# Prologue order, PSUM bank assignment of the token projections, half-height level-64 scores, and a later mix matmul in the head loop

A Trainium2 kernel in raw Bass, reviewed for correctness before it was run.

## The reference

~~~python
import jax, jax.numpy as jnp
from jax import lax
import numpy as np
D_MODEL = 1024
BATCH = 1
SEQ = 2048
DEPTH = 1
CHUNK = 64
GM_BLOCK = 128
GM_HEADS = 4
GM_HEAD_DIM = 128
GM_DIM = GM_HEADS * GM_HEAD_DIM
HG_HEADS = 4
HG_DK = 128
HG_DV = 128
HG_FDIM = HG_HEADS * HG_DK
HG_IDIM = HG_HEADS * HG_DV
N_BRANCH = 2
D_FF = 2816
CONV_W = 3
EPS = 1e-6
TINY = 1e-30
LB_MAX = 0.999
IN_SIZES = (GM_DIM, GM_DIM, HG_FDIM, HG_FDIM, HG_IDIM, HG_IDIM, N_BRANCH * D_MODEL)
IN_COLS = 2 * GM_DIM + 2 * HG_FDIM + 2 * HG_IDIM + N_BRANCH * D_MODEL
kernel_name = "hybrid_gmlp_hgrn2_convffn_trunk"
def _split_cols(z, sizes):
    outs, start = [], 0
    for s in sizes:
        outs.append(z[..., start:start + s])
        start += s
    return outs
def _rmsnorm(x, g):
    xf = x.astype(jnp.float32)
    r = lax.rsqrt(jnp.mean(xf * xf, axis=-1, keepdims=True) + EPS)
    return (xf * r).astype(x.dtype) * g
def _layernorm(x, g, b):
    xf = x.astype(jnp.float32)
    mu = jnp.mean(xf, axis=-1, keepdims=True)
    var = jnp.mean(jnp.square(xf - mu), axis=-1, keepdims=True)
    return ((xf - mu) * lax.rsqrt(var + EPS)).astype(x.dtype) * g + b
def _gmlp_branch(u, v, ln_g, ln_b, ws, bs):
    B, S, _ = v.shape
    nb = S // GM_BLOCK
    v = _layernorm(v, ln_g, ln_b)
    vb = v.reshape(B, nb, GM_BLOCK, GM_HEADS, GM_HEAD_DIM)
    pos = jnp.arange(GM_BLOCK) // CHUNK
    mask = pos[:, None] >= pos[None, :]
    w = jnp.where(mask[None], ws, 0.0).astype(v.dtype)
    mixed = jnp.einsum('hij,bnjhd->bnihd', w, vb) + bs.T[None, None, :, :, None]
    return u * mixed.reshape(B, S, GM_DIM)
def _hgrn2_chunk_step(state, inp):
    q, k, g, v = inp
    C = q.shape[2]
    G = jnp.cumsum(g, axis=2)
    causal = jnp.tril(jnp.ones((C, C), dtype=bool))[None, None, :, :, None]
    diff = G[:, :, :, None, :] - G[:, :, None, :, :]
    decay = jnp.where(causal, jnp.exp(jnp.minimum(diff, 0.0)), 0.0)
    A = jnp.einsum('bhid,bhijd,bhjd->bhij', q, decay, k)
    o = jnp.einsum('bhij,bhje->bhie', A, v) + jnp.einsum('bhid,bhde->bhie', q * jnp.exp(G), state)
    G_last = G[:, :, -1:, :]
    state = jnp.exp(G_last[:, :, 0, :])[..., None] * state + \
        jnp.einsum('bhjd,bhje->bhde', k * jnp.exp(G_last - G), v)
    return state, o
def _hgrn2_branch(q, f, i, og, lb, norm_g):
    B, S, _ = q.shape
    nc = S // CHUNK
    out_dtype = i.dtype
    qf = jax.nn.silu(q.astype(jnp.float32))
    ff = f.astype(jnp.float32)
    lb = jnp.clip(lb.astype(jnp.float32), 0.0, LB_MAX)
    forget = lb + (1.0 - lb) * jax.nn.sigmoid(ff)
    g_log = jnp.log(jnp.maximum(forget, TINY))
    k = (1.0 - lb) * jax.nn.sigmoid(-ff)
    vf = i.astype(jnp.float32)
    def to_chunks(t, d):
        return t.reshape(B, nc, CHUNK, HG_HEADS, d).transpose(1, 0, 3, 2, 4)
    xs = (to_chunks(qf, HG_DK), to_chunks(k, HG_DK), to_chunks(g_log, HG_DK), to_chunks(vf, HG_DV))
    s0 = jnp.zeros((B, HG_HEADS, HG_DK, HG_DV), jnp.float32)
    _, o = lax.scan(_hgrn2_chunk_step, s0, xs)
    o = o.transpose(1, 0, 3, 2, 4).reshape(B, S, HG_HEADS, HG_DV).astype(out_dtype)
    o = _rmsnorm(o, norm_g) * jax.nn.silu(og.reshape(B, S, HG_HEADS, HG_DV))
    return o.reshape(B, S, HG_IDIM)
def _conv_ffn(h, w_up, conv_w, conv_b, w_down):
    S = h.shape[1]
    z = h @ w_up
    zp = jnp.pad(z, ((0, 0), (CONV_W - 1, 0), (0, 0)))
    zc = conv_b + sum(zp[:, t:t + S, :] * conv_w[t] for t in range(CONV_W))
    gate, val = zc[..., :D_FF], zc[..., D_FF:]
    return (jax.nn.silu(gate) * val) @ w_down
def setup_inputs(seed: int = 0) -> dict:
    key = jax.random.key(seed)
    ks = jax.random.split(key, 20)
    f32 = jnp.float32
    def nrm(k, shape, scale):
        return jax.random.normal(k, shape, f32) * scale
    return {
        "x": nrm(ks[0], (BATCH, SEQ, D_MODEL), 1.0),
        "mix_norm": 1.0 + nrm(ks[1], (DEPTH, D_MODEL), 0.05),
        "w_in": nrm(ks[2], (DEPTH, D_MODEL, IN_COLS), D_MODEL ** -0.5),
        "gm_ln_g": 1.0 + nrm(ks[3], (DEPTH, GM_DIM), 0.05),
        "gm_ln_b": nrm(ks[4], (DEPTH, GM_DIM), 0.02),
        "gm_ws": nrm(ks[5], (DEPTH, GM_HEADS, GM_BLOCK, GM_BLOCK), GM_BLOCK ** -0.5),
        "gm_bs": 1.0 + nrm(ks[6], (DEPTH, GM_HEADS, GM_BLOCK), 0.1),
        "hg_lb_logits": nrm(ks[7], (DEPTH, HG_FDIM), 0.5),
        "hg_norm_g": 1.0 + nrm(ks[8], (DEPTH, HG_DV), 0.05),
        "w_br_gm": nrm(ks[9], (DEPTH, GM_DIM, D_MODEL), GM_DIM ** -0.5),
        "w_br_hg": nrm(ks[10], (DEPTH, HG_IDIM, D_MODEL), HG_IDIM ** -0.5),
        "w_out": nrm(ks[11], (DEPTH, D_MODEL, D_MODEL), D_MODEL ** -0.5),
        "ffn_norm": 1.0 + nrm(ks[12], (DEPTH, D_MODEL), 0.05),
        "w_up": nrm(ks[13], (DEPTH, D_MODEL, 2 * D_FF), D_MODEL ** -0.5),
        "conv_w": nrm(ks[14], (DEPTH, CONV_W, 2 * D_FF), CONV_W ** -0.5),
        "conv_b": nrm(ks[15], (DEPTH, 2 * D_FF), 0.02),
        "w_down": nrm(ks[16], (DEPTH, D_FF, D_MODEL), D_FF ** -0.5),
        "final_norm": 1.0 + nrm(ks[17], (D_MODEL,), 0.05),
    }
def reference(x, mix_norm, w_in, gm_ln_g, gm_ln_b, gm_ws, gm_bs, hg_lb_logits, hg_norm_g,
              w_br_gm, w_br_hg, w_out, ffn_norm, w_up, conv_w, conv_b, w_down, final_norm):
    p = jax.nn.softmax(hg_lb_logits.astype(jnp.float32), axis=0)
    lower_bounds = jnp.cumsum(p, axis=0) - p[0:1]
    for l in range(DEPTH):
        h = _rmsnorm(x, mix_norm[l])
        z = h @ w_in[l]
        u, v, q, f, i, og, gates = _split_cols(z, IN_SIZES)
        a = _gmlp_branch(jax.nn.gelu(u, approximate=False), jax.nn.gelu(v, approximate=False),
                         gm_ln_g[l], gm_ln_b[l], gm_ws[l], gm_bs[l])
        b = _hgrn2_branch(q, f, i, og, lower_bounds[l], hg_norm_g[l])
        gate_a, gate_b = gates[..., :D_MODEL], gates[..., D_MODEL:]
        y = jax.nn.sigmoid(gate_a) * (a @ w_br_gm[l]) + jax.nn.sigmoid(gate_b) * (b @ w_br_hg[l])
        x = x + y @ w_out[l]
        h = _rmsnorm(x, ffn_norm[l])
        x = x + _conv_ffn(h, w_up[l], conv_w[l], conv_b[l], w_down[l])
    return _rmsnorm(x, final_norm)
_drawn_inputs = setup_inputs
def setup_inputs(seed=0):
    import zlib
    import numpy as np
    out = dict(_drawn_inputs(seed))
    spreads = {}
    factors = {'gm_ln_g': 4.112,
     'gm_ln_b': 8.0,
     'hg_norm_g': 3.474,
     'conv_b': 4.232,
     'gm_bs': 2.955,
     'ffn_norm': 2.711}
    for name, (base, spread) in spreads.items():
        noise = np.random.default_rng([zlib.crc32(name.encode()), seed]).standard_normal(out[name].shape)
        drawn = base * np.exp(spread * noise) if base else spread * noise
        out[name] = __import__('jax').numpy.asarray(drawn.astype(out[name].dtype))
    for name, factor in factors.items():
        out[name] = (out[name] * factor).astype(out[name].dtype)
    return out
~~~

## The kernel before

This version passed the check below.

Parts that the change does not touch are left out, as marked.

~~~python
import concourse.bass as bass
from concourse import mybir
F32 = mybir.dt.float32
F32R = mybir.dt.float32r
U32 = mybir.dt.uint32
ACT = mybir.ActivationFunctionType
ALU = mybir.AluOpType
P = 128
D = 1024
SEQ = 2048
TT = 512
NT = SEQ // TT
NC = TT // P
KD = D // P
NH = 4
FF = 2816
KF = FF // P
EPS = 1e-6
TINY = 1e-30
LB_MAX = 0.999
LEVELS = [1, 2, 4, 8, 16, 32, 64]
GM_CHUNK = 64
U_TOK = 0
U_HEAD = U_TOK + KD
U_MIX = U_HEAD + 6 * NH
U_OUT = U_MIX + 2 * KD
U_UP = U_OUT + KD
U_DOWN = U_UP + 2 * KF
UNITS = U_DOWN + 3 * KD
DOWN_SPLIT = [0, 8, 15, KF]
B_TOK = 1
B_HEAD = B_TOK + 1
B_MIX = B_HEAD + 3 * NH
B_OUT = B_MIX + KD // 2
B_UP = B_OUT + KD // 2
B_DOWN = B_UP + KF
B_TILE = B_DOWN + KD // 2 - B_TOK
C_MIXN, C_FFNN, C_FINN = 0, KD, 2 * KD
C_LB = 3 * KD
C_LNG = C_LB + NH
C_HGN = C_LNG + NH
C_CW = C_HGN + 1
C_CB = C_CW + 3 * 2 * KF
N_PAR = C_CB + 2 * KF
class Steps:
# ... lines 46 to 53 left out
    def before(self, turn):
        return self.sem, turn * len(self.names) + self.head_start
def halves(ap, s):
    v = ap.rearrange("p (n two s) -> p n two s", two=2, s=s)
    return v[:, :, 0, :], v[:, :, 1, :]
def blocks(ap, s):
    return ap.rearrange("p (n s) -> p n s", s=s)
def spread(ap, s):
    return ap.unsqueeze(2).broadcast_to([P, ap.shape[1], s])
def build(nc, x_t, w_units, par, masks_in, ident_in, gm_wt, ln_b, gm_bs, out):
# ... lines 64 to 77 left out
    BLK = TT * 4
# ... lines 79 to 139 left out
    SLOT = BLK + 64
# ... lines 141 to 160 left out
    bank = [nc.alloc_psum_tensor(f"bank{i}", [P, TT], F32) for i in range(8)]
    def sem(name):
        return nc.alloc_semaphore(name)
    par_in, consts_in, masks_here, res_in, out_sent = sem("par_in"), sem("consts_in"), sem("masks_here"), sem("res_in"), sem("out_sent")
    ident_here = sem("ident_here")
    x_next_in = [sem("x_next_in0"), sem("x_next_in1")]
    raw_in = [sem("raw_in0"), sem("raw_in1")]
    hi_made, lo_made, unit_done = sem("hi_made"), sem("lo_made"), sem("unit_done")
    evac = [sem("evac0"), sem("evac1")]
    N_CONST = 16 * 3
    tok_act = Steps(sem("tok_act"), ["i2", "i3"] + [f"v{c}" for c in range(NC)])
    head_act = Steps(sem("head_act"), ["i_head", "sig_f", "sig_q", "sig_og", "k_tok", "o_sq", "o_rms"])
    head_pe = Steps(sem("head_pe"), ["s1", "diag", "k_tok", "s64_32", "s16_8", "s4_2", "mix", "update", "o", "o_sum"])
    names = ["forget", "floor", "qp1"]
    for s in LEVELS:
        names += [f"qr{s}", f"qp{2 * s}", f"kl{2 * s}", f"kr{2 * s}", f"t{2 * s}"]
    head_dve = Steps(sem("head_dve"), ["k"] + names + [f"vh{c}" for c in range(NC)]
                     + ["m1", "m0", "m64", "m32", "m16", "m8", "m4", "m2", "st0", "st1", "st2", "st3", "st4",
                        "mix", "a", "a_hi", "a_lo", "inv", "unit", "b", "b_hi", "b_lo"])
    ln_dve = Steps(sem("ln_dve"), [f"bn{c}" for c in range(NC)] + [f"ag{c}" for c in range(NC)] + ["inv"])
    ln_act = Steps(sem("ln_act"), ["std"])
    mix_dve = Steps(sem("mix_dve"), [f"{n}{j}" for j in range(2) for n in ("b", "a", "y", "y_hi", "y_lo")], 1)
# ... lines 183 to 211 left out
    level_place = {1: (3, 0), 64: (5, 0), 32: (5, 1), 16: (6, 0), 8: (6, 1), 4: (7, 0), 2: (7, 1)}
    def level_out(s):
        b, half = level_place[s]
        return bank[b][:, half * TT // 2:(half + 1) * TT // 2]
# ... lines 216 to 218 left out
    def _(sp):
        def load(unit, slot):
            sp.dma_start(raw[slot][:, :, :], w_units[unit]).then_inc(raw_in[slot], 16)
        def stream(t, first, last):
            with sp.Fori(0, (last - first) // 2) as i:
                for j in range(2):
                    sp.wait_ge(lo_made, t * UNITS + i * 2 + (first + j + 1))
                    load(i * 2 + (first + j + 2), j)
        def load_x(tile):
            for j in range(2):
                part = slice(j * KD // 2, (j + 1) * KD // 2)
                sp.dma_start(x_in[:, part, :], x_t[tile, :, part, :]).then_inc(x_next_in[j], 16)
        load_x(0)
        sp.dma_start(params[:, :], par).then_inc(par_in, 16)
        sp.dma_start(ident[:, :], ident_in).then_inc(ident_here, 16)
        load(0, 0)
        load(1, 1)
        for a, b in ((gm_w[:, :, :], gm_wt), (lnb_row[:, :], ln_b.broadcast_to([P, NH * P])),
                     (bs_row[:, :], gm_bs.broadcast_to([P, NH * P]))):
            sp.dma_start(a, b).then_inc(consts_in, 16)
        sp.dma_start(masks[:, :], masks_in).then_inc(masks_here, 16)
        with sp.Fori(0, NT) as t:
            stream(t, 0, 6)
            sp.wait_ge(*fin_dve.before(t + 1))
            sp.dma_start(out[t], res[:, :, :]).then_inc(out_sent, 16)
            stream(t, 6, U_MIX + 10)
            sp.wait_ge(*mix_dve.at("a1", t * (KD // 2) + 1))
            sp.dma_start(res[:, :, :], x_t[t]).then_inc(res_in, 16)
            stream(t, U_MIX + 10, U_DOWN + 4)
            sp.wait_ge(unit_done, t * UNITS + U_DOWN)
            load_x(t + 1)
            stream(t, U_DOWN + 4, UNITS)
        for c in range(0, KD, 2):
            sp.wait_ge(*fin_dve.at(f"o{c + 1}", NT))
            sp.dma_start(out[NT, :, c:c + 2, :], res[:, c:c + 2, :]).then_inc(out_sent, 16)
        sp.wait_ge(out_sent, 16 * (NT + KD // 2))
    @block.gpsimd
    def _(po):
# ... lines 257 to 261 left out
        po.wait_ge(pro_pool, 4)
        po.memset(gm_w[GM_CHUNK:P, :, 0:GM_CHUNK], 0.0).then_inc(pro_pool, 1)
        po.wait_ge(pro_pool, 5)
        with po.Fori(0, (NT * UNITS + 2) // 2) as i:
# ... lines 266 to 270 left out
    def _(act):
        def weights_hi(t, u, i=0):
            slot = u % 2
            act.wait_ge(unit_done, t * UNITS + i + (u + 1))
            act.wait_ge(raw_in[slot], t * (8 * UNITS) + i * 8 + 16 * (u // 2 + 2))
            act.activation(w_hi[slot][:, :, :], raw[slot][:, :, :], ACT.Copy).then_inc(hi_made, 1)
        def pre_square(turn, c):
            if c % (KD // 2) == 0:
                act.wait_ge(x_next_in[c // (KD // 2)], turn * 16 + 16)
            if c >= 2:
                act.wait_ge(*pre_dve.before(turn * KD + c - 1))
            act.activation(h_f32[c % 2][:, :], x_in[:, c, :], ACT.Square).then_inc(*pre_act.did("sq"))
        def norm_rms(turn):
            act.wait_ge(*norm_pe.at("ssq", turn))
            act.activation(tok_n[:, 0, :], bank[6][:, 0:NC], ACT.Sqrt, bias=eps[:, 0:1],
                           scale=1.0 / D).then_inc(*norm_act.did("rms"))
        def norm_hi(turn, a, b):
            for c in range(a, b):
                act.wait_ge(*norm_dve.at(f"f{c}", turn))
                act.activation(h_hi[:, c, :], h_f32[c % 2][:, :], ACT.Copy).then_inc(*norm_act.did(f"hi{c}"))
        for c in range(KD):
            pre_square(0, c)
        for j in range(2):
            act.sem_inc(evac[j], 1)
            act.wait_ge(raw_in[j], 16)
            act.activation(w_hi[j][:, :, :], raw[j][:, :, :], ACT.Copy).then_inc(hi_made, 1)
        act.wait_ge(pro_dve, 1)
        norm_rms(0)
        norm_hi(0, 0, KD)
        act.wait_ge(pro_dve, 2)
        act.activation(lower[:, 1, :], lower[:, 0, :], ACT.Exp).then_inc(pro_act, 1)
        act.wait_ge(pro_pool, 4)
        act.wait_ge(pro_dve, 8)
        def final_rms(turn):
            act.wait_ge(*fin_pe.at("ssq", turn))
            act.activation(tok_r[:, 0, :], bank[4][:, 0:NC], ACT.Sqrt, bias=eps[:, 0:1],
                           scale=1.0 / D).then_inc(*fin_act.did("rms"))
        with act.Fori(0, NT) as t:
            for u in range(4):
                weights_hi(t, U_TOK + u)
                if u == 0:
                    final_rms(t)
            for c in range(2):
                act.activation(i_tok[:, c, :], bank[c][:, :], ACT.Copy).then_inc(evac[c], 1)
            for c in range(2, NC):
                act.activation(i_tok[:, c, :], bank[c][:, :], ACT.Copy).then_inc(*tok_act.did(f"i{c}"))
            for u in range(4, 8):
                weights_hi(t, U_TOK + u)
            for c in range(NC):
                act.activation(v_tok[:, c, :], bank[4 + c][:, :], ACT.Gelu).then_inc(*tok_act.did(f"v{c}"))
            act.wait_ge(*ln_dve.at(f"ag{NC - 1}", t))
            act.activation(spreads[:, 0, :], moments[:, :, 1], ACT.Sqrt, bias=eps[:, 0:1]).then_inc(*ln_act.did("std"))
            act.wait_ge(out_sent, t * 16 + 16)
            with act.Fori(0, NH) as h:
                it = t * NH + h
                u = h * 6
                act.activation(blocks(i_head[:, :], P), i_tok[:, :, bass.ts(h, P)],
                               ACT.Copy).then_inc(*head_act.did("i_head"))
                weights_hi(t, U_HEAD, u)
                act.activation(sig_f[:, :], bank[0][:, :], ACT.Sigmoid).then_inc(*head_act.did("sig_f"))
                act.activation(sig_nf[:, :], bank[0][:, :], ACT.Sigmoid, scale=-1.0).then_inc(evac[0], 1)
                weights_hi(t, U_HEAD + 1, u)
                act.activation(sig_q[:, :], bank[1][:, :], ACT.Sigmoid).then_inc(*head_act.did("sig_q"))
                weights_hi(t, U_HEAD + 2, u)
                act.activation(gate_a_head[:, h, :], bank[0][:, :], ACT.Sigmoid).then_inc(evac[0], 1)
                weights_hi(t, U_HEAD + 3, u)
                act.activation(sig_og[:, :], bank[1][:, :], ACT.Sigmoid).then_inc(*head_act.did("sig_og"))
                weights_hi(t, U_HEAD + 4, u)
                act.activation(gate_b_head[:, h, :], bank[0][:, :], ACT.Sigmoid).then_inc(evac[0], 1)
                act.wait_ge(*head_pe.at("k_tok", it))
                act.activation(k_tok[:, :], bank[2][:, :], ACT.Copy).then_inc(*head_act.did("k_tok"))
                weights_hi(t, U_HEAD + 5, u)
                act.activation(u_act[:, h, :], bank[1][:, :], ACT.Gelu).then_inc(evac[1], 1)
                act.wait_ge(*head_pe.at("o", it))
                act.activation(head_o[:, :], bank[4][:, :], ACT.Square).then_inc(*head_act.did("o_sq"))
                act.wait_ge(*head_pe.at("o_sum", it))
                act.activation(head_o[:, :], bank[5][:, :], ACT.Sqrt, bias=eps[:, 0:1],
                               scale=1.0 / P).then_inc(*head_act.did("o_rms"))
            for p in range(KD // 2):
                weights_hi(t, U_MIX + 4 * p)
                act.activation(gate_a[NH + p], bank[0][:, :], ACT.Sigmoid).then_inc(evac[0], 1)
                weights_hi(t, U_MIX + 4 * p + 1)
                act.activation(gate_b[NH + p], bank[1][:, :], ACT.Sigmoid).then_inc(evac[1], 1)
                for j in range(2):
                    weights_hi(t, U_MIX + 4 * p + 2 + j)
            with act.Fori(0, KD // 2) as p:
                it = t * (KD // 2) + p
                for j in range(2):
                    weights_hi(t, U_OUT + j, p * 2)
                    act.wait_ge(evac[j], t * B_TILE + p + (B_OUT + 1))
                    if j == 0:
                        act.wait_ge(*out_dve.before(it))
# ... lines 363 to 366 left out
                    act.wait_ge(*out_dve.at(f"f{j}", it))
                    act.activation(h_hi[:, p * 2 + j, :], h_f32[j][:, :], ACT.Copy).then_inc(*out_act.did(f"hi{j}"))
            weights_hi(t, U_UP)
            act.wait_ge(*ffn_pe.at("ssq", t))
            act.activation(tok_f[:, 0, :], bank[4][:, 0:NC], ACT.Sqrt, bias=eps[:, 0:1],
                           scale=1.0 / D).then_inc(*ffn_act.did("rms"))
            act.wait_ge(*ffn_pe.at("spread", t))
            act.activation(rms_inv[:, :], bank[5][:, :], ACT.Copy).then_inc(*ffn_act.did("inv"))
            weights_hi(t, U_UP + 1)
            act.wait_ge(*up_dve.at("e0", t * KF))
# ... lines 377 to 382 left out
            for p in range(KD // 2):
                for j in range(2):
# ... lines 385 to 393 left out
                    c = 2 * p + j
                    act.wait_ge(evac[j], t * B_TILE + (B_DOWN + p + 1))
                    act.wait_ge(*res_dve.before(t * KD + c))
                    act.activation(sq_r[:, :], res[:, c, :], ACT.Square).then_inc(*res_act.did("sq"))
        final_rms(NT)
    @block.vector
    def _(dve):
        def inverse(tok, diag, steps, turn):
            dve.reciprocal(tok[:, 1, :], tok[:, 0, :]).then_inc(*steps.did("inv"))
            dve.wait_ge(*steps.at("inv", turn))
            dve.tensor_tensor(blocks(diag[:, :], P), ident[:, :].unsqueeze(1).broadcast_to([P, NC, P]),
                              spread(tok[:, 1, :], P), ALU.mult).then_inc(*steps.did("diag"))
        def pre_sum(turn, c):
            dve.wait_ge(*pre_act.at("sq", turn * KD + c))
            dve.wait_ge(*pre_dve.before(turn * KD + c))
            dve.tensor_tensor(sum_n[:, :], sum_n[:, :], h_f32[c % 2][:, :], ALU.add).then_inc(*pre_dve.did("sum"))
        def norm_inv(turn):
            dve.wait_ge(*norm_act.at("rms", turn))
            inverse(tok_n, diag_n, norm_dve, turn)
        def norm_parts(turn, src, col, a, b):
            def whole(c):
                if c == 0:
                    dve.wait_ge(*norm_pe.at("spread", turn))
                else:
                    dve.wait_ge(*norm_dve.at(f"lo{c - 2}" if c > 1 else "diag", turn))
                dve.scalar_tensor_tensor(out=h_f32[c % 2][:, :], in0=src[:, c, :], scalar=par_col(col + c),
                                         in1=bank[7][:, :], op0=ALU.mult, op1=ALU.mult).then_inc(*norm_dve.did(f"f{c}"))
# ... lines 421 to 425 left out
                dve.wait_ge(*norm_act.at(f"hi{c}", turn))
                dve.tensor_tensor(h_lo[:, c, :], h_f32[c % 2][:, :], h_hi[:, c, :].bitcast(F32),
                                  ALU.subtract).then_inc(*norm_dve.did(f"lo{c}"))
        for steps in (mix_dve, out_dve, res_dve, pre_dve, up_dve, fin_dve):
            dve.sem_inc(steps.sem, steps.head_start)
        dve.memset(sum_n[:, :], 0.0)
        dve.memset(ones[:, :], 1.0)
        dve.memset(eps[:, :], EPS).then_inc(pro_dve, 1)
        dve.wait_ge(pro_dve, 1)
        for c in range(KD):
            pre_sum(0, c)
        dve.wait_ge(ident_here, 16)
        dve.wait_ge(par_in, 16)
        norm_inv(0)
        norm_parts(0, x_in, C_MIXN, 0, KD)
        lb = par_col(C_LB, NH)
        dve.tensor_tensor(lower[:, 0, :], lb, lb, ALU.subtract).then_inc(pro_dve, 1)
        dve.wait_ge(pro_act, 1)
        dve.reciprocal(lower[:, 2, :], lower[:, 1, :]).then_inc(pro_dve, 1)
        dve.wait_ge(pro_dve, 3)
        dve.tensor_tensor(lower[:, 3, :], lower[:, 1, :], lower[:, 2, :], ALU.mult).then_inc(pro_dve, 1)
        dve.wait_ge(pro_dve, 4)
        dve.tensor_tensor(lower[:, 1, :], lower[:, 3, :], lower[:, 3, :], ALU.subtract).then_inc(pro_dve, 1)
        dve.wait_ge(pro_dve, 5)
        dve.tensor_scalar(lower[:, 2, :], lower[:, 1, :], 0.0, LB_MAX, ALU.max, ALU.min).then_inc(pro_dve, 1)
        dve.wait_ge(pro_dve, 6)
        dve.tensor_scalar(lower[:, 3, :], lower[:, 2, :], -1.0, 1.0, ALU.mult, ALU.add).then_inc(pro_dve, 1)
        dve.wait_ge(consts_in, N_CONST)
        dve.wait_ge(pro_pe, 1)
        dve.tensor_tensor(gm_b[:, :, :], blocks(bank[4][:, :], P), blocks(bs_row[:, :], P), ALU.add).then_inc(pro_dve, 1)
        dve.wait_ge(pro_pool, 4)
        dve.wait_ge(masks_here, 16)
        dve.wait_ge(pro_dve, 8)
        def final_out(turn):
            dve.wait_ge(*fin_act.at("rms", turn))
            inverse(tok_r, diag_r, fin_dve, turn)
            dve.wait_ge(*fin_pe.at("spread", turn))
            for c in range(KD):
                dve.scalar_tensor_tensor(out=res[:, c, :], in0=res[:, c, :], scalar=par_col(C_FINN + c),
                                         in1=bank[5][:, :], op0=ALU.mult,
                                         op1=ALU.mult).then_inc(*fin_dve.did(f"o{c}"))
        with dve.Fori(0, NT) as t:
            dve.memset(scores[:, :], 0.0).then_inc(*zero_dve.did("scores"))
            final_out(t)
            for c in range(NC):
                dve.wait_ge(*tok_act.at(f"v{c}", t))
                dve.bn_stats(out=stats[:, c, :], in_=v_tok[:, c, :]).then_inc(*ln_dve.did(f"bn{c}"))
            dve.wait_ge(*ln_dve.at(f"bn{NC - 1}", t))
# ... lines 474 to 478 left out
            with dve.Fori(0, NH) as h:
# ... lines 480 to 482 left out
                def then(name):
                    dve.wait_ge(*head_dve.at(name, it))
                dve.wait_ge(evac[0], used + 1)
                dve.tensor_scalar(kp[1][:, :], sig_nf[:, :], keep, None, ALU.mult).then_inc(*head_dve.did("k"))
                dve.wait_ge(*head_act.at("sig_f", it))
                dve.tensor_scalar(total[1][:, :], sig_f[:, :], keep, lower[:, 2, bass.ds(h, 1)], ALU.mult,
                                  ALU.add).then_inc(*head_dve.did("forget"))
                then("forget")
                dve.tensor_scalar(total[1][:, :], total[1][:, :], TINY, None, ALU.max).then_inc(*head_dve.did("floor"))
                dve.wait_ge(*head_act.at("sig_q", it))
                dve.tensor_tensor(q0[:, :], sig_q[:, :], bank[1][:, :], ALU.mult).then_inc(evac[1], 1)
                then("floor")
                dve.wait_ge(evac[1], used + 1)
                dve.tensor_tensor(qp[:, :], q0[:, :], total[1][:, :], ALU.mult).then_inc(*head_dve.did("qp1"))
                for s in LEVELS:
# ... lines 498 to 502 left out
                    t_l, t_r = t_l[:, :, 0], t_r[:, :, 0]
                    dve.tensor_copy(blocks(q_right[s][:, :], s), q_r).then_inc(*head_dve.did(f"qr{s}"))
                    then(f"qr{s}")
                    dve.tensor_tensor(q_r, blocks(q_right[s][:, :], s), spread(t_l, s),
# ... lines 507 to 510 left out
                dve.wait_ge(*head_act.at("sig_og", it))
                dve.tensor_tensor(og_act[:, :], sig_og[:, :], bank[1][:, :], ALU.mult).then_inc(evac[1], 1)
                dve.wait_ge(*ln_dve.at("inv", t))
                for c in range(NC):
                    dve.tensor_scalar(v_head[:, c * P:(c + 1) * P], v_tok[:, c, bass.ts(h, P)], moments[:, c, 0:1],
                                      spreads[:, 1, c:c + 1], ALU.subtract, ALU.mult).then_inc(*head_dve.did(f"vh{c}"))
                for n, (s, made, before) in enumerate(((1, "s1", f"t{P}"), (0, "diag", "m1"), (64, "s64_32", "m0"),
                                                       (32, "s64_32", "m64"), (16, "s16_8", "m32"),
                                                       (8, "s16_8", "m16"), (4, "s4_2", "m8"), (2, "s4_2", "m4"))):
                    dve.wait_ge(*zero_dve.at("scores", t))
                    dve.wait_ge(*head_pe.at(made, it))
                    then(before)
                    dve.memset(scratch[:, n:n + 1], 0.0)
                    if s:
                        dve.copy_predicated(halves(scores[:, :], s)[1], blocks(mask_of[s], s),
                                            blocks(level_out(s), s)).then_inc(*head_dve.did(f"m{s}"))
                    else:
                        dve.copy_predicated(scores[:, :], mask_of[0], bank[4][:, :]).then_inc(*head_dve.did("m0"))
                dve.tensor_copy(state[:, 0, :], carry[:, h, :]).then_inc(*head_dve.did("st0"))
                dve.wait_ge(*head_pe.at("update", it))
                for c in range(NC):
                    then(f"st{c}")
                    dve.scalar_tensor_tensor(out=state[:, c + 1, :] if c + 1 < NC else carry[:, h, :],
                                             in0=state[:, c, :], scalar=total[P][:, c:c + 1],
                                             in1=bank[2][:, c * P:(c + 1) * P], op0=ALU.mult,
                                             op1=ALU.add).then_inc(*head_dve.did(f"st{c + 1}"))
                dve.wait_ge(*head_pe.at("mix", it))
                dve.scalar_tensor_tensor(out=blocks(gm_mix[:, :], P), in0=blocks(bank[3][:, :], P),
                                         scalar=par_dyn(C_LNG, h),
                                         in1=gm_b[:, bass.ds(h, 1), :].broadcast_to([P, NC, P]),
                                         op0=ALU.mult, op1=ALU.add).then_inc(*head_dve.did("mix"))
                then("mix")
                dve.wait_ge(evac[1], used + 3)
                dve.tensor_tensor(gm_mix[:, :], gm_mix[:, :], u_act[:, h, :], ALU.mult).then_inc(*head_dve.did("a"))
                then("a")
# ... lines 546 to 559 left out
                dve.tensor_tensor(b_lo[:, h, :], head_o[:, :], b_hi[:, h, :].bitcast(F32),
                                  ALU.subtract).then_inc(*head_dve.did("b_lo"))
            dve.wait_ge(evac[0], t * B_TILE + B_MIX)
            for c in range(KD):
                p, j = c // 2, c % 2
                def then(name):
                    dve.wait_ge(*mix_dve.at(name, t * (KD // 2) + p))
                if c >= NH:
                    dve.wait_ge(evac[1], t * B_TILE + (B_MIX + c - NH + 1))
                dve.wait_ge(unit_done, t * UNITS + (U_MIX + 4 * p + 2 + j + 1))
                dve.tensor_tensor(br_b[:, :], gate_b[c], bank[4 + j][:, :],
# ... lines 571 to 573 left out
                then(f"a{j}")
                dve.tensor_tensor(y_f32[:, :], br_a[:, :], br_b[:, :], ALU.add).then_inc(*mix_dve.did(f"y{j}"))
                then(f"y{j}")
                dve.tensor_copy(y_hi[:, c, :], y_f32[:, :]).then_inc(*mix_dve.did(f"y_hi{j}"))
# ... lines 578 to 581 left out
            with dve.Fori(0, KD // 2) as p:
# ... lines 583 to 585 left out
                for j in range(2):
                    c = p * 2 + j
                    dve.wait_ge(unit_done, t * UNITS + p * 2 + (U_OUT + j + 1))
                    dve.tensor_tensor(res[:, c, :], res[:, c, :], bank[j][:, :], ALU.add).then_inc(evac[j], 1)
                    dve.wait_ge(evac[j], t * B_TILE + p + (B_OUT + 1))
                    dve.wait_ge(*out_dve.before(it))
                    dve.tensor_scalar(h_f32[j][:, :], res[:, c, :], par_dyn(C_FFNN + j, p * 2), None,
# ... lines 593 to 603 left out
            with dve.Fori(0, KF) as f:
# ... lines 605 to 607 left out
                for j in range(2):
# ... lines 609 to 614 left out
                    dve.tensor_scalar(z[j][:, 0:2], halo[:, col, :], 1.0, None, ALU.mult).then_inc(*up_dve.did(f"in{j}"))
                    dve.wait_ge(evac[j], t * B_TILE + f + (B_UP + 1))
                    dve.tensor_scalar(halo[:, col + 2 * KF, :], z[j][:, TT:TT + 2], 1.0, None,
                                      ALU.mult).then_inc(*up_dve.did(f"keep{j}"))
                    dve.tensor_scalar(conv[j][:, :], z[j][:, 2:TT + 2], par_dyn(C_CW + 4 * KF, ch), par_dyn(C_CB, ch),
                                      ALU.mult, ALU.add).then_inc(*up_dve.did(f"c{j}"))
                    for tap, name, before in ((1, "d", "c"), (0, "e", "d")):
                        then(f"{before}{j}")
                        dve.scalar_tensor_tensor(out=conv[j][:, :], in0=z[j][:, tap:TT + tap],
                                                 scalar=par_dyn(C_CW + 2 * KF * tap, ch), in1=conv[j][:, :],
                                                 op0=ALU.mult, op1=ALU.add).then_inc(*up_dve.did(f"{name}{j}"))
                dve.wait_ge(*up_act.at("silu", it))
                then("e1")
# ... lines 628 to 636 left out
            for p in range(KD // 2):
                if p == 2:
                    norm_inv(t + 1)
                for j in range(2):
# ... lines 641 to 646 left out
                    dve.wait_ge(unit_done, t * UNITS + (U_DOWN + 3 * c + 3))
                    dve.tensor_tensor(res[:, c, :], res[:, c, :], bank[j][:, :], ALU.add).then_inc(evac[j], 1)
                    dve.wait_ge(*res_act.at("sq", t * KD + c))
                    if c:
                        dve.wait_ge(*res_dve.before(t * KD + c))
                    dve.tensor_tensor(sum_r[:, :], sum_r[:, :], sq_r[:, :], ALU.add).then_inc(*res_dve.did("sum"))
        final_out(NT)
    @block.tensor
    def _(pe):
        def products(t, u, i, dst, rhs_hi, rhs_lo, n, first=True, last=True, off=0, ready=None, done=True):
            slot = u % 2
            if ready is None:
# ... lines 659 to 673 left out
            if done:
                mm.then_inc(unit_done, 1)
        def from_h(t, u, i, b, uses, ready=None):
            pe.wait_ge(evac[b], uses)
            products(t, u, i, bank[b][:, :], lambda k: h_hi[:, k, :], lambda k: h_lo[:, k, :], KD, ready=ready)
        def token_sums(dst, sums):
            for c in range(NC):
                mm = pe.matmul(dst[:, c:c + 1], sums[:, c * P:(c + 1) * P], ones[:, 0:1], start=True, stop=True)
            return mm
        def norm_spread(dst, diag, dve_steps, pe_steps, turn):
            pe.wait_ge(*dve_steps.at("diag", turn))
            pe.matmul(dst[:, :], ones[:, :], diag[:, :], start=True, stop=True).then_inc(*pe_steps.did("spread"))
        def for_tokens(t, n, dst, waits):
            u, slot = U_TOK + n, n % 2
            n %= 4
            pe.wait_ge(lo_made, t * UNITS + (u + 1))
            for k in range(2 * n, 2 * n + 2):
                cols = slice((k % 2) * NC, (k % 2 + 1) * NC)
                w = [w_hi[slot][:, cols, :], w_lo[slot][:, cols, :]]
                if waits:
                    pe.wait_ge(*norm_act.at(f"hi{k}", t))
                    pe.wait_ge(*norm_dve.at(f"lo{k}", t))
                for c in range(NC):
                    tok = slice(c * P, (c + 1) * P)
                    pe.matmul(dst[c][:, :], h_hi[:, k, tok], w[0], start=k == 0, stop=False)
                    pe.matmul(dst[c][:, :], h_hi[:, k, tok], w[1], start=False, stop=False)
                    mm = pe.matmul(dst[c][:, :], h_lo[:, k, tok], w[0], start=False, stop=k == KD - 1)
            mm.then_inc(unit_done, 1)
        def flip(dst, src):
            for c in range(NC):
                mm = pe.transpose(dst[:, c * P:(c + 1) * P], src[:, c * P:(c + 1) * P], ident[:, :])
            return mm
        def level(s):
            dst = level_out(s)
            for c in range(NC):
                mm = pe.matmul(dst[:, c * P // 2:(c + 1) * P // 2], kp[s][:, c * P:(c + 1) * P],
                               q_right[s][:, c * P // 2:(c + 1) * P // 2], start=True, stop=True)
            return mm
        pe.wait_ge(*pre_dve.at("sum", KD - 1))
        token_sums(bank[6], sum_n).then_inc(*norm_pe.did("ssq"))
        norm_spread(bank[7], diag_n, norm_dve, norm_pe, 0)
        pe.wait_ge(pro_pool, 5)
        for h in range(NH):
            mm = pe.matmul(bank[4][:, h * P:(h + 1) * P], lnb_row[:, h * P:(h + 1) * P], gm_w[:, h, :],
                           start=True, stop=True)
        mm.then_inc(pro_pe, 1)
        with pe.Fori(0, NT) as t:
            for j in range(2):
                pe.wait_ge(evac[j], t * B_TILE + B_TOK)
            for n in range(4):
                for_tokens(t, n, bank[0:4], True)
                if n == 0:
                    pe.wait_ge(pro_dve, 8)
                    pe.wait_ge(*res_dve.before(t * KD))
                    token_sums(bank[4], sum_r).then_inc(*fin_pe.did("ssq"))
                if n == 1:
                    norm_spread(bank[5], diag_r, fin_dve, fin_pe, t)
            pe.wait_ge(*fin_dve.before(t + 1))
            for n in range(4, 8):
                for_tokens(t, n, bank[4:8], False)
            with pe.Fori(0, NH) as h:
                it = t * NH + h
                u = h * 6
                used = t * B_TILE + h * 3 + B_HEAD
                from_h(t, U_HEAD, u, 0, used)
                from_h(t, U_HEAD + 1, u, 1, used)
                from_h(t, U_HEAD + 2, u, 0, used + 1)
                from_h(t, U_HEAD + 3, u, 1, used + 1)
                pe.wait_ge(*tok_act.at(f"v{NC - 1}", t))
                pe.wait_ge(*head_dve.at("qr1", it))
                level(1).then_inc(*head_pe.did("s1"))
                for c in range(NC):
                    cols = slice(c * P, (c + 1) * P)
                    mm = pe.matmul(bank[4][:, cols], kp[1][:, cols], q0[:, cols], start=True, stop=True)
                mm.then_inc(*head_pe.did("diag"))
                from_h(t, U_HEAD + 4, u, 0, used + 2)
                pe.wait_ge(*head_dve.at(f"t{P}", it))
                flip(bank[2], kp[P]).then_inc(*head_pe.did("k_tok"))
                for a, b in ((64, 32), (16, 8), (4, 2)):
                    level(a)
                    level(b).then_inc(*head_pe.did(f"s{a}_{b}"))
                from_h(t, U_HEAD + 5, u, 1, used + 2)
                pe.wait_ge(*head_dve.at("m1", it))
                for c in range(NC):
                    cols = slice(c * P, (c + 1) * P)
                    mm = pe.matmul(bank[3][:, cols], v_head[:, cols], gm_w[:, h, :], start=True, stop=True)
                mm.then_inc(*head_pe.did("mix"))
                pe.wait_ge(*head_dve.at("m2", it))
                pe.wait_ge(*head_act.at("k_tok", it))
                pe.wait_ge(*head_act.at("i_head", it))
                for c in range(NC):
                    cols = slice(c * P, (c + 1) * P)
                    mm = pe.matmul(bank[2][:, cols], k_tok[:, cols], i_head[:, cols], start=True, stop=True)
                mm.then_inc(*head_pe.did("update"))
                for c in range(NC):
                    cols = slice(c * P, (c + 1) * P)
                    pe.matmul(bank[4][:, cols], i_head[:, cols], scores[:, cols], start=True, stop=False)
                    pe.wait_ge(*head_dve.at(f"st{c}", it))
                    mm = pe.matmul(bank[4][:, cols], state[:, c, :], qp[:, cols], start=False, stop=True)
                mm.then_inc(*head_pe.did("o"))
                pe.wait_ge(*head_act.at("o_sq", it))
                pe.matmul(bank[5][:, :], ones[:, :], head_o[:, :], start=True,
                          stop=True).then_inc(*head_pe.did("o_sum"))
            def gates(u, uses):
                for j in range(2):
                    from_h(t, U_MIX + j, u, j, uses)
            def branches(j, u):
                products(t, U_MIX + 2 + j, u, bank[4 + j][:, :], lambda k: b_hi[:, k, :],
                         lambda k: b_lo[:, k, :], NH, done=False)
                products(t, U_MIX + 2 + j, u, bank[6 + j][:, :], lambda k: a_hi[:, k, :],
# ... lines 784 to 793 left out
            def project(i, uses, ready=None):
                for j in range(2):
                    pe.wait_ge(evac[j], uses)
                    products(t, U_OUT + j, i, bank[j][:, :], lambda k: y_hi[:, k, :], lambda k: y_lo[:, k, :], KD,
                             ready=ready if j == 0 else None)
# ... lines 799 to 806 left out
            token_sums(bank[4], sum_r).then_inc(*ffn_pe.did("ssq"))
            pe.wait_ge(evac[1], t * B_TILE + B_UP)
            for n in range(2):
                at = n * KD // 2
# ... lines 811 to 826 left out
            for c in range(KD):
                pe.wait_ge(evac[c % 2], t * B_TILE + (B_DOWN + c // 2))
                down(c, 0, up_dve.at("g_lo", t * KF + (KF - 1)) if c == 0 else None)
                if c == 3:
# ... lines 831 to 838 left out
_ORDER = ("x_t", "w_units", "par", "masks_in", "ident_in", "gm_wt", "ln_b", "gm_bs")
# ... lines 840 to 880 left out
def _masks():
    import numpy as np
    j = np.arange(P)[:, None]
    parts = [np.tile(j == np.arange(P)[None], (1, NC))]
    for s in LEVELS:
        i = np.arange(P // 2)[None]
        parts.append(np.tile((j // (2 * s) == i // s) & (j % (2 * s) < s), (1, NC)))
    return np.concatenate(parts, axis=1).astype(np.uint32)
def kernel(**inputs):
# ... lines 890 to 912 left out
    args = [nc.dram_tensor(n, arrays[n].shape, mybir.dt.from_np(arrays[n].dtype), kind="ExternalInput").ap()
            for n in _ORDER]
    out = nc.dram_tensor("out", (NT + 1, P, KD, TT), F32, kind="ExternalOutput").ap()
# ... lines 916 to 920 left out
~~~

## The change

The change removes stalls at the start of the kernel and at each tile boundary. The lower-bound arithmetic runs while `x` is still loading. The first token projection starts in banks 2 and 3, so it need not wait for the last down-projection evacuations from banks 0 and 1. The bias product moves to bank 6, so the `pro_dve` waits can come later. In the head loop the level-64 scores are computed and copied only for the 64 key rows that the mask can select, and the gMLP mix matmul moves behind the recurrence matmuls so that it leaves the critical path.

~~~diff
--- before.py
+++ after.py
@@ -27,8 +27,9 @@
 U_UP = U_OUT + KD
 U_DOWN = U_UP + 2 * KF
 UNITS = U_DOWN + 3 * KD
 DOWN_SPLIT = [0, 8, 15, KF]
+I_BANKS = (2, 3, 0, 1)
 B_TOK = 1
 B_HEAD = B_TOK + 1
 B_MIX = B_HEAD + 3 * NH
 B_OUT = B_MIX + KD // 2
@@ -167,11 +168,11 @@
     raw_in = [sem("raw_in0"), sem("raw_in1")]
     hi_made, lo_made, unit_done = sem("hi_made"), sem("lo_made"), sem("unit_done")
     evac = [sem("evac0"), sem("evac1")]
     N_CONST = 16 * 3
-    tok_act = Steps(sem("tok_act"), ["i2", "i3"] + [f"v{c}" for c in range(NC)])
+    tok_act = Steps(sem("tok_act"), ["i0", "i1"] + [f"v{c}" for c in range(NC)])
     head_act = Steps(sem("head_act"), ["i_head", "sig_f", "sig_q", "sig_og", "k_tok", "o_sq", "o_rms"])
-    head_pe = Steps(sem("head_pe"), ["s1", "diag", "k_tok", "s64_32", "s16_8", "s4_2", "mix", "update", "o", "o_sum"])
+    head_pe = Steps(sem("head_pe"), ["s1", "diag", "k_tok", "s64_32", "s16_8", "s4_2", "update", "o", "mix", "o_sum"])
     names = ["forget", "floor", "qp1"]
     for s in LEVELS:
         names += [f"qr{s}", f"qp{2 * s}", f"kl{2 * s}", f"kr{2 * s}", f"t{2 * s}"]
     head_dve = Steps(sem("head_dve"), ["k"] + names + [f"vh{c}" for c in range(NC)]
@@ -227,10 +228,10 @@
         def load_x(tile):
             for j in range(2):
                 part = slice(j * KD // 2, (j + 1) * KD // 2)
                 sp.dma_start(x_in[:, part, :], x_t[tile, :, part, :]).then_inc(x_next_in[j], 16)
+        sp.dma_start(params[:, :], par).then_inc(par_in, 16)
         load_x(0)
-        sp.dma_start(params[:, :], par).then_inc(par_in, 16)
         sp.dma_start(ident[:, :], ident_in).then_inc(ident_here, 16)
         load(0, 0)
         load(1, 1)
         for a, b in ((gm_w[:, :, :], gm_wt), (lnb_row[:, :], ln_b.broadcast_to([P, NH * P])),
@@ -287,8 +288,10 @@
         def norm_hi(turn, a, b):
             for c in range(a, b):
                 act.wait_ge(*norm_dve.at(f"f{c}", turn))
                 act.activation(h_hi[:, c, :], h_f32[c % 2][:, :], ACT.Copy).then_inc(*norm_act.did(f"hi{c}"))
+        act.wait_ge(pro_dve, 2)
+        act.activation(lower[:, 1, :], lower[:, 0, :], ACT.Exp).then_inc(pro_act, 1)
         for c in range(KD):
             pre_square(0, c)
         for j in range(2):
             act.sem_inc(evac[j], 1)
@@ -296,12 +299,9 @@
             act.activation(w_hi[j][:, :, :], raw[j][:, :, :], ACT.Copy).then_inc(hi_made, 1)
         act.wait_ge(pro_dve, 1)
         norm_rms(0)
         norm_hi(0, 0, KD)
-        act.wait_ge(pro_dve, 2)
-        act.activation(lower[:, 1, :], lower[:, 0, :], ACT.Exp).then_inc(pro_act, 1)
         act.wait_ge(pro_pool, 4)
-        act.wait_ge(pro_dve, 8)
         def final_rms(turn):
             act.wait_ge(*fin_pe.at("ssq", turn))
             act.activation(tok_r[:, 0, :], bank[4][:, 0:NC], ACT.Sqrt, bias=eps[:, 0:1],
                            scale=1.0 / D).then_inc(*fin_act.did("rms"))
@@ -309,18 +309,18 @@
             for u in range(4):
                 weights_hi(t, U_TOK + u)
                 if u == 0:
                     final_rms(t)
-            for c in range(2):
-                act.activation(i_tok[:, c, :], bank[c][:, :], ACT.Copy).then_inc(evac[c], 1)
-            for c in range(2, NC):
-                act.activation(i_tok[:, c, :], bank[c][:, :], ACT.Copy).then_inc(*tok_act.did(f"i{c}"))
+            for c in range(NC):
+                freed = (evac[I_BANKS[c]], 1) if c >= 2 else tok_act.did(f"i{c}")
+                act.activation(i_tok[:, c, :], bank[I_BANKS[c]][:, :], ACT.Copy).then_inc(*freed)
             for u in range(4, 8):
                 weights_hi(t, U_TOK + u)
             for c in range(NC):
                 act.activation(v_tok[:, c, :], bank[4 + c][:, :], ACT.Gelu).then_inc(*tok_act.did(f"v{c}"))
             act.wait_ge(*ln_dve.at(f"ag{NC - 1}", t))
             act.activation(spreads[:, 0, :], moments[:, :, 1], ACT.Sqrt, bias=eps[:, 0:1]).then_inc(*ln_act.did("std"))
+            act.wait_ge(pro_dve, 8)
             act.wait_ge(out_sent, t * 16 + 16)
             with act.Fori(0, NH) as h:
                 it = t * NH + h
                 u = h * 6
@@ -431,14 +431,9 @@
         dve.memset(sum_n[:, :], 0.0)
         dve.memset(ones[:, :], 1.0)
         dve.memset(eps[:, :], EPS).then_inc(pro_dve, 1)
         dve.wait_ge(pro_dve, 1)
-        for c in range(KD):
-            pre_sum(0, c)
-        dve.wait_ge(ident_here, 16)
         dve.wait_ge(par_in, 16)
-        norm_inv(0)
-        norm_parts(0, x_in, C_MIXN, 0, KD)
         lb = par_col(C_LB, NH)
         dve.tensor_tensor(lower[:, 0, :], lb, lb, ALU.subtract).then_inc(pro_dve, 1)
         dve.wait_ge(pro_act, 1)
         dve.reciprocal(lower[:, 2, :], lower[:, 1, :]).then_inc(pro_dve, 1)
@@ -449,11 +444,16 @@
         dve.wait_ge(pro_dve, 5)
         dve.tensor_scalar(lower[:, 2, :], lower[:, 1, :], 0.0, LB_MAX, ALU.max, ALU.min).then_inc(pro_dve, 1)
         dve.wait_ge(pro_dve, 6)
         dve.tensor_scalar(lower[:, 3, :], lower[:, 2, :], -1.0, 1.0, ALU.mult, ALU.add).then_inc(pro_dve, 1)
+        for c in range(KD):
+            pre_sum(0, c)
+        dve.wait_ge(ident_here, 16)
+        norm_inv(0)
+        norm_parts(0, x_in, C_MIXN, 0, KD)
         dve.wait_ge(consts_in, N_CONST)
         dve.wait_ge(pro_pe, 1)
-        dve.tensor_tensor(gm_b[:, :, :], blocks(bank[4][:, :], P), blocks(bs_row[:, :], P), ALU.add).then_inc(pro_dve, 1)
+        dve.tensor_tensor(gm_b[:, :, :], blocks(bank[6][:, :], P), blocks(bs_row[:, :], P), ALU.add).then_inc(pro_dve, 1)
         dve.wait_ge(pro_pool, 4)
         dve.wait_ge(masks_here, 16)
         dve.wait_ge(pro_dve, 8)
         def final_out(turn):
@@ -520,11 +520,12 @@
                     dve.wait_ge(*zero_dve.at("scores", t))
                     dve.wait_ge(*head_pe.at(made, it))
                     then(before)
                     dve.memset(scratch[:, n:n + 1], 0.0)
+                    rows = P // 2 if s == P // 2 else P
                     if s:
-                        dve.copy_predicated(halves(scores[:, :], s)[1], blocks(mask_of[s], s),
-                                            blocks(level_out(s), s)).then_inc(*head_dve.did(f"m{s}"))
+                        dve.copy_predicated(halves(scores[0:rows, :], s)[1], blocks(mask_of[s][0:rows, :], s),
+                                            blocks(level_out(s)[0:rows, :], s)).then_inc(*head_dve.did(f"m{s}"))
                     else:
                         dve.copy_predicated(scores[:, :], mask_of[0], bank[4][:, :]).then_inc(*head_dve.did("m0"))
                 dve.tensor_copy(state[:, 0, :], carry[:, h, :]).then_inc(*head_dve.did("st0"))
                 dve.wait_ge(*head_pe.at("update", it))
@@ -682,20 +683,22 @@
             return mm
         def norm_spread(dst, diag, dve_steps, pe_steps, turn):
             pe.wait_ge(*dve_steps.at("diag", turn))
             pe.matmul(dst[:, :], ones[:, :], diag[:, :], start=True, stop=True).then_inc(*pe_steps.did("spread"))
-        def for_tokens(t, n, dst, waits):
+        def for_tokens(t, n, dst, is_i):
             u, slot = U_TOK + n, n % 2
             n %= 4
             pe.wait_ge(lo_made, t * UNITS + (u + 1))
             for k in range(2 * n, 2 * n + 2):
                 cols = slice((k % 2) * NC, (k % 2 + 1) * NC)
                 w = [w_hi[slot][:, cols, :], w_lo[slot][:, cols, :]]
-                if waits:
+                if is_i:
                     pe.wait_ge(*norm_act.at(f"hi{k}", t))
                     pe.wait_ge(*norm_dve.at(f"lo{k}", t))
                 for c in range(NC):
                     tok = slice(c * P, (c + 1) * P)
+                    if is_i and k == 0 and c >= 2:
+                        pe.wait_ge(evac[I_BANKS[c]], t * B_TILE + B_TOK)
                     pe.matmul(dst[c][:, :], h_hi[:, k, tok], w[0], start=k == 0, stop=False)
                     pe.matmul(dst[c][:, :], h_hi[:, k, tok], w[1], start=False, stop=False)
                     mm = pe.matmul(dst[c][:, :], h_lo[:, k, tok], w[0], start=False, stop=k == KD - 1)
             mm.then_inc(unit_done, 1)
@@ -703,32 +706,30 @@
             for c in range(NC):
                 mm = pe.transpose(dst[:, c * P:(c + 1) * P], src[:, c * P:(c + 1) * P], ident[:, :])
             return mm
         def level(s):
-            dst = level_out(s)
+            dst, rows = level_out(s), P // 2 if s == P // 2 else P
             for c in range(NC):
-                mm = pe.matmul(dst[:, c * P // 2:(c + 1) * P // 2], kp[s][:, c * P:(c + 1) * P],
+                mm = pe.matmul(dst[0:rows, c * P // 2:(c + 1) * P // 2], kp[s][:, c * P:c * P + rows],
                                q_right[s][:, c * P // 2:(c + 1) * P // 2], start=True, stop=True)
             return mm
         pe.wait_ge(*pre_dve.at("sum", KD - 1))
         token_sums(bank[6], sum_n).then_inc(*norm_pe.did("ssq"))
         norm_spread(bank[7], diag_n, norm_dve, norm_pe, 0)
         pe.wait_ge(pro_pool, 5)
         for h in range(NH):
-            mm = pe.matmul(bank[4][:, h * P:(h + 1) * P], lnb_row[:, h * P:(h + 1) * P], gm_w[:, h, :],
+            mm = pe.matmul(bank[6][:, h * P:(h + 1) * P], lnb_row[:, h * P:(h + 1) * P], gm_w[:, h, :],
                            start=True, stop=True)
         mm.then_inc(pro_pe, 1)
         with pe.Fori(0, NT) as t:
-            for j in range(2):
-                pe.wait_ge(evac[j], t * B_TILE + B_TOK)
             for n in range(4):
-                for_tokens(t, n, bank[0:4], True)
+                for_tokens(t, n, [bank[b] for b in I_BANKS], True)
                 if n == 0:
-                    pe.wait_ge(pro_dve, 8)
                     pe.wait_ge(*res_dve.before(t * KD))
                     token_sums(bank[4], sum_r).then_inc(*fin_pe.did("ssq"))
                 if n == 1:
                     norm_spread(bank[5], diag_r, fin_dve, fin_pe, t)
+            pe.wait_ge(pro_dve, 8)
             pe.wait_ge(*fin_dve.before(t + 1))
             for n in range(4, 8):
                 for_tokens(t, n, bank[4:8], False)
             with pe.Fori(0, NH) as h:
@@ -752,13 +753,8 @@
                 for a, b in ((64, 32), (16, 8), (4, 2)):
                     level(a)
                     level(b).then_inc(*head_pe.did(f"s{a}_{b}"))
                 from_h(t, U_HEAD + 5, u, 1, used + 2)
-                pe.wait_ge(*head_dve.at("m1", it))
-                for c in range(NC):
-                    cols = slice(c * P, (c + 1) * P)
-                    mm = pe.matmul(bank[3][:, cols], v_head[:, cols], gm_w[:, h, :], start=True, stop=True)
-                mm.then_inc(*head_pe.did("mix"))
                 pe.wait_ge(*head_dve.at("m2", it))
                 pe.wait_ge(*head_act.at("k_tok", it))
                 pe.wait_ge(*head_act.at("i_head", it))
                 for c in range(NC):
@@ -770,8 +766,12 @@
                     pe.matmul(bank[4][:, cols], i_head[:, cols], scores[:, cols], start=True, stop=False)
                     pe.wait_ge(*head_dve.at(f"st{c}", it))
                     mm = pe.matmul(bank[4][:, cols], state[:, c, :], qp[:, cols], start=False, stop=True)
                 mm.then_inc(*head_pe.did("o"))
+                for c in range(NC):
+                    cols = slice(c * P, (c + 1) * P)
+                    mm = pe.matmul(bank[3][:, cols], v_head[:, cols], gm_w[:, h, :], start=True, stop=True)
+                mm.then_inc(*head_pe.did("mix"))
                 pe.wait_ge(*head_act.at("o_sq", it))
                 pe.matmul(bank[5][:, :], ones[:, :], head_o[:, :], start=True,
                           stop=True).then_inc(*head_pe.did("o_sum"))
             def gates(u, uses):
~~~

## The check

The check is the build for the chip, then a run in the instruction-level simulator with its race detector on. The run must end, and the outputs must be finite and agree with the reference within bounds. The ways it can end:

A. it passes
B. a data race: two accesses to the same memory (SBUF, PSUM or DRAM) that nothing orders, a PSUM bank conflict among them
C. a semaphore race: a wait that different increments can meet, or an increment or clear that is not ordered with a wait and can change what the wait sees
D. deadlock or hang: instructions wait on each other for ever, whether the build finds the cycle, the simulator stops, or the run times out
E. NaN or inf turns up in an output or on the way
F. wrong values: finite, but they differ from the reference by more than the check allows
G. a read of memory that was never written or still holds another tile's data, or an access out of bounds
H. the build refuses the kernel: no space, an operand or instruction that the hardware rules do not allow, or a check of the builder such as low-precision accumulation
I. the chip stops the program with an error

## The review, before the run

**Banks 0 to 3 in the token phase.**
- PE writes chunk c to `bank[I_BANKS[c]]`, and ACT reads the same bank into `i_tok[:, c, :]`, so token order is kept.
- Banks 0 and 1 are still guarded. At `k == 0 and c >= 2` PE waits for `evac[0]` and `evac[1]` to reach `t * B_TILE + B_TOK`. `B_TILE = B_DOWN + KD // 2 - B_TOK` makes that the final count of the previous tile.
- ACT then adds one to each, giving `B_HEAD = 2` in tile 0. This is what `from_h(t, U_HEAD, u, 0, used)` needs. ACT's increment follows unit 3, so it cannot overtake DVE's increments.
- Banks 2 and 3 are written with no evac wait. In the code shown, their last readers are the previous tile's head (`k_tok`, `st1` to `st4`, `mix`). PE has since waited on DVE's out, up and down steps.
- Their next writers, `level(1)` and `flip(bank[2], …)`, come after the `v3` wait on `tok_act`. The `i0` and `i1` increments precede `v3` on that same semaphore.

**Bank 6 in the prologue.**
- `token_sums` writes it and ACT reads it for `rms`. DVE waits on `rms` and makes `diag`; PE waits on `diag` before the bias matmuls. The reuse is therefore ordered.
- DVE's `gm_b` read makes `pro_dve` 8: eps 1, the lower chain 2 to 7, `gm_b` 8. PE waits for 8 before units 4 to 7 overwrite banks 4 to 7.
- Bank 4 has no prologue user left, so `token_sums(bank[4], sum_r)` needs only `res_dve` and the earlier `pro_pool` 5.

**ACT's later `pro_dve` 8 wait.** If `bs_row` shares memory with `i_tok` or `v_tok`, this wait could matter. PE's `norm_spread` after unit 1 waits on `fin_dve` "diag", which DVE reaches only after its own wait for 8. ACT writes `i_tok` after unit 3, so the order holds transitively. Before that point ACT writes only weight slots and `tok_r`. `eps` is covered by the earlier waits.

**Prologue deadlock.** DVE needs `par_in` and produces 2. ACT waits for 2, runs Exp and sets `pro_act`. DVE finishes the chain and enters `pre_sum`, while ACT enters `pre_square`. SP issues every load involved without waiting. There is no cycle. `par_in` still precedes `norm_parts`, and `ident_here` still precedes `norm_inv`.

**Head order.**
- The `head_pe` names now end `update, o, mix, o_sum`, matching issue order, so the counts hold over all 16 heads.
- Mix reads `v_head` and overwrites bank 3. PE has waited for `m2`, which is later than every `vh` step and `m1`.
- DVE waits for `mix` after `st4`. PE's `o` needs only `st3`. ACT needs `o`, and `o_sum` needs `o_sq`. There is no cycle.
- `v_head` and bank 3 are not rewritten until DVE has passed the mix wait.

**Level 64.**
- The mask is `(j // 128 == i // 64) & (j % 128 < 64)`, true only for j below 64.
- PE uses 64 stationary columns `c * P : c * P + rows` and writes partitions 0 to 63. DVE reads exactly those rows of the mask and bank 5 and writes those rows of scores, so no unwritten PSUM is read.
- Rows 64 to 127 are not touched by this copy, as the mask left them before.
- Shapes agree at [64, 4, 64]. The conditional in `dst, rows = …` binds only to `rows`.

**PSUM rules.** The open accumulation groups of units 0 to 3 sit in separate banks, and the sums and the spread go to banks 4 and 5. The Trainium skill's PSUM page says a first matmul clears the written bits of its own bank only, so no group is disturbed. Mix in bank 3 runs beside DVE on bank 2 and ACT on bank 4, which are different banks.

**Numerics.** Every product and every accumulation order is unchanged.

**Least trusted place.** The mix matmul now reads `v_head` while ACT may write `head_o` for `o_sq`, and while DVE writes `state`. This is safe only if those buffers do not overlap in SBUF, and the allocation lines are not shown. A left-out use of the removed names `i2` or `i3` would also break the build, but nothing visible suggests one.

Chances: A 0.83, B 0.08, C 0.01, D 0.02, E 0.01, F 0.02, G 0.01, H 0.02, I 0.00.

Forecast: A

## The result

The version passed the check.

## Which parts matter

Each of these was run through the same check:

- the change without its part at lines 291 to 316 (from `for c in range(KD):`) of the kernel before: was refused by the build ("AssertionError: ('i0', 'i2') /   line 918, in kernel: build(nc, *args, out) /   line 271, in build: @block.scalar")
- the change without its part at lines 721 to 774 (from `for j in range(2):`) of the kernel before: was refused by the build ("AssertionError: ('update', 'mix') /   line 919, in kernel: build(nc, *args, out) /   line 655, in build: @block.tensor")

## Why

**What the runs decide.** The whole change passed. Both runs with a part left out were refused by the build, and both refusals concern the order of step names.
- Without the ACT part, ACT still records `i2` first, while `tok_act` now starts with `"i0", "i1"`: `('i0', 'i2')`.
- Without the PE part, PE still issues mix before update, while `head_pe` now lists `"update", "o", "mix"`: `('update', 'mix')`.

So the name lists and the issue order had to change together. Neither run reached the simulator. They do not show that any particular wait is needed. The rest below is from reading the code.

**Banks 0 to 3 at a tile's start.** PE writes chunk c to `bank[I_BANKS[c]]`, and ACT reads it back through the same tuple. Chunks 2 and 3 use banks 0 and 1, and PE holds them with `pe.wait_ge(evac[I_BANKS[c]], t * B_TILE + B_TOK)`. ACT adds its evac increments for those same chunks, so tile 0 goes from 1 to `B_HEAD`, which is 2. Attaching the increments to chunks 0 and 1 instead would make the evac counts follow the reads of banks 2 and 3, so those counts alone would no longer cover ACT's reads of banks 0 and 1 (not run).

Banks 2 and 3 need no evac wait. Their last visible readers belong to the previous tile's head loop, and PE has since waited on later DVE work such as `up_dve.at("g_lo", …)`. Their next writers come after `pe.wait_ge(*tok_act.at(f"v{NC - 1}", t))`, and `i0` and `i1` precede that step.

**Bias product in bank 6.** ACT reads the sum of squares from bank 6 for `rms`. DVE makes `diag` after `rms`, PE waits for `diag` in `norm_spread`, and only then writes the bias. DVE's `gm_b` read raises `pro_dve` to 8, and PE now waits for 8 just before units 4 to 7 enter banks 4 to 7. Had the bias stayed in bank 4 with the wait moved, `token_sums(bank[4], sum_r)` could have overwritten it before DVE read it (not run).

**Prologue.** On DVE, `dve.wait_ge(pro_act, 1)` now comes before every `pre_sum`. On ACT, the Exp that raises `pro_act` now comes before every `pre_square`, and it needs only `pro_dve` 2, which DVE raises before its own wait. Had the Exp stayed after the squares, ACT would have stopped at the third square for the first sum, while DVE, ahead of that sum in its code, waited for the Exp. Both would wait for ever (not run; the run without the ACT part stopped at the name check first). `params` is loaded without a wait, so `par_in` is always met.

**Mix after the recurrence.** DVE reaches the `vh` steps and `m1` before `m2`, and PE has waited for `m2`, so `v_head` is ready and bank 3 is free. DVE asks for `mix` only after `st4`. PE's `o` needs `st3` at most, so nothing waits in a ring. The next trip's `level(1)` waits for that trip's `qr1`, which DVE reaches after reading bank 3.

**Level 64.** The mask requires `j % (2 * s) < s`, which for s = 64 selects rows 0 to 63 only. PE produces those 64 rows and DVE reads only those 64, so unwritten PSUM is not touched. The positions written in `scores` are the same as before.

**Not settled.** Reuse that depends on the omitted buffer layout is covered only by the passing check. No run removed a single wait.

## On a chip

The simulator pass does not show that the intended stalls became shorter on the chip; no timing is shown. The Trainium skill's page on ScalarE activation tables says functions are evaluated as piecewise cubics with per-function error, so the Exp, Gelu, Sigmoid and Sqrt results would need a comparison on the chip too. Whether the simulator models those tables is not shown.

## The review in hindsight

The forecast of a pass was right. The deciding steps were the ones that followed each removed or delayed wait to what replaced it: the evac counts up to `B_HEAD = 2`, the `rms`, `diag`, bias chain for bank 6, and the prologue cycle check on `par_in`, `pro_dve` 2 and `pro_act`.

The line "The `head_pe` names now end `update, o, mix, o_sum`, matching issue order" named the property that the second run with a part left out tested: the build refused it with `('update', 'mix')`. The remark that a leftover use of `i2` would break the build matches the first such run, `('i0', 'i2')`.

The review put least trust in a possible SBUF overlap around `v_head`. The passing run, with the race detector on, gave no sign of one. One detail there was off: mix comes after PE's wait for `st3`, the last write of `state` in a head, so the DVE step that can run beside it is `st4`, which writes `carry`.

## What to carry to other kernels

When instructions that mark named steps are reordered or renamed, check the step list against the issue order in the same edit; here the build refused both half-done versions. A builder check of that kind stops at names, so it says nothing about whether the semaphores still cover each buffer. For a wait that moves later or disappears, list the accesses that it used to separate, for each bank and each SBUF buffer, and find what still orders them. A `first_mm` matmul clears the written bits of the whole bank on the quadrants it writes, by the Trainium skill's PSUM page, so check too that no accumulation group is open in a bank that takes on a new use.
